# A change to a kernel

A Trainium2 kernel in raw Bass. Each change is traced through the code before it is run; then its result is given, and at the end why.

## The inputs

From the reference program:

~~~python
D_MODEL = 1024
BATCH = 1
SEQ = 512
DEPTH = 1
CHUNK = 64
D_MIX = D_MODEL
RET_WIDTH = D_MIX // 2
RET_HEADS = 4
RET_HEAD_DIM = RET_WIDTH // RET_HEADS
POOL_WIDTH = D_MIX - RET_WIDTH
POOL_WINDOWS = (2, 4, 8, 16)
POOL_GROUPS = len(POOL_WINDOWS)
POOL_GROUP_WIDTH = POOL_WIDTH // POOL_GROUPS
D_IN = 4 * RET_WIDTH + POOL_WIDTH
ROPE_BASE = 10000.0
N_EXPERTS = 32
TOP_K = 4
D_FF_EXPERT = D_MODEL
SWIGLU_LIMIT = 7.0
SWIGLU_ALPHA = 1.702
MOE_BLOCK = 128
EPS = 1e-6
kernel_name = "hybrid_retention_pool_moe_block"
_drawn_inputs = setup_inputs
def setup_inputs(seed: int = 0) -> dict:
    key = jax.random.key(seed)
    ks = jax.random.split(key, 16)
    f32 = jnp.float32
    L, E, D, F = DEPTH, N_EXPERTS, D_MODEL, D_FF_EXPERT
    return {
        "x": jax.random.normal(ks[0], (BATCH, SEQ, D), f32),
        "norm_mix_w": 1.0 + 0.02 * jax.random.normal(ks[1], (L, D), f32),
        "w_in": jax.random.normal(ks[2], (L, D, D_IN), f32) * D ** -0.5,
        "ret_norm_w": 1.0 + 0.02 * jax.random.normal(ks[3], (L, RET_WIDTH), f32),
        "w_pool": jax.random.normal(ks[4], (L, POOL_GROUPS, POOL_GROUP_WIDTH, POOL_GROUP_WIDTH), f32) * POOL_GROUP_WIDTH ** -0.5,
        "pool_scale": 1.0 + 0.02 * jax.random.normal(ks[5], (L, POOL_WIDTH), f32),
        "w_out": jax.random.normal(ks[6], (L, D_MIX, D), f32) * D_MIX ** -0.5,
        "norm_ffn_w": 1.0 + 0.02 * jax.random.normal(ks[7], (L, D), f32),
        "w_router": jax.random.normal(ks[8], (L, D, E), f32) * D ** -0.5,
        "b_router": 0.01 * jax.random.normal(ks[9], (L, E), f32),
        "w_gu": jax.random.normal(ks[10], (L, E, D, 2 * F), f32) * D ** -0.5,
        "b_gu": 0.02 * jax.random.normal(ks[11], (L, E, 2 * F), f32),
        "w_down": jax.random.normal(ks[12], (L, E, F, D), f32) * F ** -0.5,
        "b_down": 0.02 * jax.random.normal(ks[13], (L, E, D), f32),
        "norm_final_w": 1.0 + 0.02 * jax.random.normal(ks[14], (D,), f32),
    }
def setup_inputs(seed=0):
    import zlib
    import numpy as np
    out = dict(_drawn_inputs(seed))
    spreads = {}
    factors = {'ret_norm_w': 3.325, 'b_gu': 6.197, 'b_down': 7.044, 'norm_final_w': 2.87}
    for name, (base, spread) in spreads.items():
        noise = np.random.default_rng([zlib.crc32(name.encode()), seed]).standard_normal(out[name].shape)
        drawn = base * np.exp(spread * noise) if base else spread * noise
        out[name] = __import__('jax').numpy.asarray(drawn.astype(out[name].dtype))
    for name, factor in factors.items():
        out[name] = (out[name] * factor).astype(out[name].dtype)
    return out
~~~

## The kernel

This version passes the check below. Parts that the changes do not touch are left out, as marked.

~~~python
from contextlib import ExitStack
import concourse.bass as bass
from concourse import mybir
ALU = mybir.AluOpType
ACT = mybir.ActivationFunctionType
AX_X = mybir.AxisListType.X
F32 = mybir.dt.float32
BF16 = mybir.dt.bfloat16
F16 = mybir.dt.float16
I32 = mybir.dt.int32
U32 = mybir.dt.uint32
P = 128
CAP = 88
EPS = 1e-6
# ... lines 15 to 19 left out
SCALE_X = 16.0
SCALE_W = 32.0
SCALE_A = 64.0
UNSCALE = 1.0 / (SCALE_X * SCALE_W)
def build_program(nc, x, norm_mix_w, w_in, ret_norm_w, w_pool, pool_scale, w_out, norm_ffn_w, w_router,
                  b_router, w_gu, b_gu, w_down, b_down, norm_final_w, rope, decay, small, out):
    _, S, D = x.shape
    E = w_router.shape[2]
    F = w_down.shape[2]
    NT = S // P
    KD = D // P
    W = w_in.shape[2] // 5
    H = W // P
# ... lines 33 to 36 left out
    GU_CH = KD
    DN_CH = F // P // 2
    CH = GU_CH + DN_CH
    RAW = CH // 2
# ... lines 41 to 45 left out
    assert D == F and W == 512 and H == 4 and NT == 4 and GU_CH == 8 and S == 512 and PER * CAP <= 512 and CAP <= P - E
    y_rows = nc.dram_tensor("y_rows", [BLOCKS * FIRST, D], F32, kind="Internal").ap()
    with ExitStack() as ctx:
        def sb(name, shape, dt=F32):
            return ctx.enter_context(nc.sbuf_tensor(name, shape, dt))
        def sem(name):
            return ctx.enter_context(nc.semaphore(name))
        ring = sb("ring", [P, CH, SLOT])
        arena = sb("arena", [P, 24160])
# ... lines 55 to 58 left out
        x_sb = region(NT * D).rearrange("p (t d) -> p t d", t=NT)
        reg_h = region(KD * S)
        reg_vg = region(2048 + 2048 + 2560)
        reg_d = region(2048)
        reg_r = region(2048)
        reg_p = region(2112 + 1056 + 2048)
        hT = reg_h.bitcast(F16).rearrange("p (i k s) -> p i k s", i=2, k=KD)
        mixT = reg_h.rearrange("p (k s) -> p k s", k=KD)
        v_sb = reg_vg[:, 0:2048].rearrange("p (t c) -> p t c", t=NT)
# ... lines 68 to 74 stand in the diff
        rot = reg_r[:, 1024:2048].rearrange("p (b c) -> p b c", b=2)
        PADS = 16
        pT = reg_p[:, 0:2112].rearrange("p (g c) -> p g c", g=H)
        psum_a = reg_p[:, 2112:2112 + 528]
        psum_b = reg_p[:, 2640:2640 + 528]
# ... lines 80 to 82 left out
        bgu_raw = mixtok[:, 0, :]
        parts = reg_vg[:, 0:4096].bitcast(F16).rearrange("p (i t d) -> p i t d", i=2, t=NT)
        nf_row = reg_vg[:, 4096:5120]
        h2T = reg_d.rearrange("p (b k c) -> p b k c", b=2, k=KD)
        xn2 = reg_r.rearrange("p (b c) -> p b c", b=2)
        xT = reg_h[:, 0:KD * CAP].bitcast(F16).rearrange("p (i k c) -> p i k c", i=2, k=KD)
        actT = reg_h[:, 768:768 + KD * CAP].bitcast(F16).rearrange("p (i k c) -> p i k c", i=2, k=KD)
        act32 = reg_d[:, 0:PER * CAP].rearrange("p (b c) -> p b c", b=2)
        yT = reg_h[:, 1536:1536 + KD * CAP].rearrange("p (k c) -> p k c", k=KD)
# ... lines 92 to 99 left out
        def got(t):
            if t == 0:
                return reg_vg[:, 0:4096].rearrange("p (k d) -> p k d", k=TOP_K)
# ... lines 103 to 111 left out
        sm = sb("sm", [P, small.shape[1]])
        ident = sm[:, 0:128]
# ... lines 114 to 117 left out
        ranks = sm[:, 384:384 + RANKS]
        tri = sb("tri", [P, P], BF16)
        ones = sb("ones", [P, P], BF16)
        wp_sb = sb("wp_sb", [P, H, P])
        wr_sb = sb("wr_sb", [P, KD, E])
# ... lines 123 to 129 stand in the diff
        var = sb("var", [P, 16, 4])
        std = sb("std", [P, 16, 4])
        rstd = sb("rstd", [P, 16, 4])
        nwt = sb("nwt", [P, 4])
        logit = sb("logit", [P, NT, E])
        top8 = sb("top8", [P, NT, 8])
        idx8 = sb("idx8", [P, NT, 8], U32)
        idxf = sb("idxf", [P, NT, 8])
        negmax = sb("negmax", [P, NT])
        expo = sb("expo", [P, NT, TOP_K])
        esum = sb("esum", [P, NT])
        einv = sb("einv", [P, NT])
        gates = sb("gates", [P, NT, TOP_K])
        chosen = sb("chosen", [P, NT, E])
        chosen_b = sb("chosen_b", [P, NT, E], BF16)
        rank1 = sb("rank1", [P, E, NT])
        rank_row = sb("rank_row", [P, NT, E])
        passed_b = sb("passed_b", [P, NT, E])
        row_f = sb("row_f", [P, NT * TOP_K])
        row_u = sb("row_u", [P, NT * TOP_K], U32)
        fetch_gates = sb("fetch_gates", [P, NT, TOP_K])
        past_first = sb("past_first", [P, NT])
        count_i = sb("count_i", [P, E], I32)
        count_max = sb("count_max", [P, 1])
        count_max_i = sb("count_max_i", [P, 1], I32)
        ps = ctx.enter_context(nc.psum_tensor("ps", [P, 8, 512], F32))
        wide = [("z", n) for n in range(16)]
# ... lines 157 to 164 stand in the diff
            turned += [("h2", t, 0), ("h2", t, 1), ("log", t, 0), ("log", t, 1)]
        turned += [("h2", 3, 0), ("h2", 3, 1), ("log", 3, 0), ("pos", 0)]
        bank_of, turn_of = {}, {}
        for first, order in ((0, wide), (4, turned)):
            for n, key in enumerate(order):
                bank_of[key], turn_of[key] = first + n % 4, n // 4
        empty = {key for key in turned if key[0] == "log" and key[2] == 1}
        uses = [0] * 8
        for key in wide + turned:
# ... lines 174 to 177 left out
        def bank(key):
            return ps[:, bank_of[key], :]
        def take(pe, key):
            if turn_of[key]:
                pe.wait_ge(bank_free[bank_of[key]], turn_of[key])
        def emptied(eng, key):
            eng.wait_ge(bank_free[bank_of[key]], turn_of[key] + 1)
        def free(ins, key):
# ... lines 186 to 191 stand in the diff
        dec_loaded = sem("dec_loaded")
        norms_loaded = sem("norms_loaded")
        wpool_loaded = sem("wpool_loaded")
        router_loaded = sem("router_loaded")
        bgu_loaded = sem("bgu_loaded")
        rw_loaded = sem("rw_loaded")
        consts_made = sem("consts_made")
        bgu_turned = sem("bgu_turned")
        ss_ready = sem("ss_ready")
        std_ready = sem("std_ready")
        xn_ready = sem("xn_ready")
        x_turned = sem("x_turned")
        hT_ready = sem("hT_ready")
        z_done = sem("z_done")
        win_high = sem("win_high")
# ... lines 207 to 213 stand in the diff
        sig_gate = sem("sig_gate")
        silu_ready = sem("silu_ready")
        gate_ready = sem("gate_ready")
        pad_ready = sem("pad_ready")
        scores_done = sem("scores_done")
# ... lines 219 to 285 left out
        def win(c):
            return ring[:, WIN_RAW[c]:WIN_RAW[c] + 2, :].rearrange("p s c -> p (s c)")
        def win_split(c):
            return ring[:, WIN_SPLIT[c]:WIN_SPLIT[c] + 2, :].bitcast(F16)
        def win_half(a, half):
            return a[..., half * KD * W // 2:(half + 1) * KD * W // 2]
# ... lines 292 to 294 left out
        def load_chunk(sp, c, e):
            dst = ring[:, c % RAW, :]
# ... lines 297 to 299 left out
            src = w_down[0, bass.ds(e, 1), r:r + 2 * P, :].rearrange("a (j p) c -> p (a j) c", p=P)
# ... lines 301 to 328 left out
        MISC = ps[:, 6:8, :]
        GU = ps[:, 0:4, 0:PER * CAP]
        YT = ps[:, 4:6, 0:4 * CAP]
        def pe_gather(pe, i):
            for d in range(KD):
                o = (MISC if i == 0 else YT)[:, d // 4, (d % 4) * CAP:(d % 4 + 1) * CAP]
                for t in range(NT):
                    mm = pe.matmul(o, parts[:, i, t, d * P:(d + 1) * P], onehot[:, t, :],
                                   start=(t == 0), stop=(t == NT - 1), skip_group_check=True)
            return mm
        def product(pe, o, w, col, src, k, start, stop):
            for n, (i, j) in enumerate(((0, 0), (0, 1), (1, 0))):
                mm = pe.matmul(o, w[:, i, col:col + P], src[:, j, k, :], start=start and n == 0,
# ... lines 342 to 345 left out
        def pe_gu(pe, k, b):
            for j in range(PER):
                f = gu_tile(b, j)
                mm = product(pe, GU[:, b, j * CAP:(j + 1) * CAP], split_of(k), f * P, xT, k,
                             k == 0 and j == 0, k == KD - 1)
            return mm
        def pe_down(pe, f):
            for d in range(KD):
                mm = product(pe, YT[:, d // 4, (d % 4) * CAP:(d % 4 + 1) * CAP], split_of(GU_CH + f // 2),
                             (f % 2) * D + d * P, actT, f, f == 0 and d % 4 == 0, f == KD - 1)
            return mm
        def pe_turn_rows(pe):
            for d in range(KD):
                mm = pe.transpose(MISC[0:CAP, d // 4, (d % 4) * P:(d % 4 + 1) * P], yT[:, d, :], ident)
# ... lines 360 to 365 left out
        def act_xT(act, i):
            src = (MISC if i == 0 else YT)[:, :, 0:4 * CAP]
# ... lines 368 to 384 left out
        def act_ah(act, b):
            return act.activation(actT[:, 0, 2 * b:2 * b + 2, :].rearrange("p j c -> p (j c)"), act32[:, b % 2], ACT.Copy)
        def dve_al(dve, b):
            return dve.tensor_tensor(actT[:, 1, 2 * b:2 * b + 2, :].rearrange("p j c -> p (j c)"), act32[:, b % 2],
                                     actT[:, 0, 2 * b:2 * b + 2, :].rearrange("p j c -> p (j c)"), ALU.subtract)
        def act_sig(act, b):
            return act.activation(sig[:, b % 2], gub[:, b % 2, 0], ACT.Sigmoid, scale=ALPHA)
        def act_yT(act, half):
            return act.activation(yT[:, 4 * half:4 * half + 4, :].rearrange("p k c -> p (k c)"),
                                  YT[:, half, :], ACT.Copy, scale=1.0 / (SCALE_A * SCALE_W))
        def act_row(act, half, rows=y_row):
            return act.activation(rows[0:CAP, half * 512:(half + 1) * 512], MISC[0:CAP, half, :], ACT.Copy)
        def store_rows(act, row):
            return act.dma_start(y_rows[bass.ds(row, CAP), :], y_row[0:CAP, :])
        def further_blocks(eng, block, skip_block, setup=None):
            most = eng.value_load(count_max_i[0:1, 0:1], min_val=0, max_val=S)
            with eng.If(most > CAP):
                if setup:
                    setup()
                with eng.Fori(0, E) as e:
                    c = eng.value_load(count_i[0:1, bass.ds(e, 1)], min_val=0, max_val=S)
                    with eng.Fori(1, BLOCKS) as b:
                        with eng.If(c > b * CAP):
                            block(e, b, e * (BLOCKS - 1) + b)
                            eng.sem_inc(passed, 1)
# ... lines 410 to 413 left out
                eng.nop()
            with eng.Else():
                eng.nop()
            eng.nop()
            return most
# ... lines 419 to 427 stand in the diff
                elif c == 4:
                    sp.wait_ge(win_low, 3)
                    sp.wait_ge(win_pool_low, 1)
                sp.dma_start(win(c).rearrange("p (k c) -> p k c", k=KD), src).then_inc(win_loaded[c], 16)
                if c == 1:
                    sp.dma_start(reg_r[:, 0:1024], rope).then_inc(rope_loaded, 16)
                    sp.dma_start(reg_d, decay).then_inc(dec_loaded, 16)
                    sp.dma_start(rw_sb[:, :], ret_norm_w[0:1, :].to_broadcast([P, W])).then_inc(rw_loaded, 16)
                    sp.dma_start(wp_sb[:, :, :], w_pool[0].rearrange("g c d -> c g d")).then_inc(wpool_loaded, 16)
                    sp.dma_start(wr_sb[:, :, :], w_router[0].rearrange("(k p) e -> p k e", p=P)).then_inc(router_loaded, 16)
                    sp.dma_start(br_sb[:, :], b_router[0:1, :].to_broadcast([P, E])).then_inc(router_loaded, 16)
# ... lines 439 to 441 left out
            sp.wait_ge(win_low, 5)
            sp.dma_start(ring[:, 4:6, :].rearrange("p s (a c) -> p (s a) c", a=2),
                         w_out[0, W:2 * W, :].rearrange("(k p) c -> p k c", p=P)).then_inc(wout_loaded[1], 16)
            sp.wait_ge(z_done, 12)
            sp.dma_start(ring[:, 6:8, :].rearrange("p s (a c) -> p (s a) c", a=2),
                         w_out[0, 0:W, :].rearrange("(k p) c -> p k c", p=P)).then_inc(wout_loaded[0], 16)
            sp.wait_ge(win_low, 9)
            expert0((2, 3))
            sp.wait_ge(z_done, 20)
# ... lines 451 to 466 left out
            def one(e, b, n):
# ... lines 468 to 472 left out
            def skip():
                for s in range(RAW):
                    sp.sem_inc(more_loaded[s], 32)
            def clear():
                sp.wait_ge(zeros_ready, 1)
                sp.dma_start(y_rows[FIRST:BLOCKS * FIRST, :].rearrange("(n p) d -> p n d", p=P),
                             zeros.unsqueeze(1).to_broadcast([P, (BLOCKS - 1) * FIRST // P, D])).then_inc(cleared, 16)
# ... lines 480 to 486 left out
        def _(pool):
            pool.memset(ones[:, :], 1.0).then_inc(consts_made, 1)
            pool.memset(pT[:, :, 0:PADS], 0.0).then_inc(pad_ready, 1)
            pool.wait_ge(win_high, 4)
            pool.tensor_tensor(win_half(win_split(1)[:, 1], 1), win_half(win(1), 1), win_half(win_split(1)[:, 0], 1),
                               ALU.subtract).then_inc(win_pool_low, 1)
            pool.wait_ge(rw_loaded, 16)
            for t in range(NT):
                pool.wait_ge(silu_ready, t + 1)
                pool.tensor_tensor(gate_sb[:, t, :], gate_sb[:, t, :], rw_sb[:, :], ALU.mult).then_inc(gate_ready, 1)
            step = 0
            pool.wait_ge(pad_ready, 1)
            for n, g in enumerate(reversed(range(H))):
                emptied(pool, ("z", 16 + n))
                src = pT[:, g, :]
# ... lines 502 to 504 left out
                while w < WINDOWS[g]:
                    dst = psum_a if src is not psum_a else psum_b
                    pool.tensor_tensor(dst[:, w:PADS + S], src[:, w:PADS + S], src[:, 0:PADS + S - w], ALU.add)\
                        .then_inc(pool_step, 1)
                    pool.memset(dst[:, 0:w], 0.0).then_inc(pool_step, 1)
                    step += 2
                    pool.wait_ge(pool_step, step)
                    src = dst
                    w *= 2
                pool.tensor_tensor(src[:, PADS:2 * PADS], src[:, PADS:2 * PADS], corr[:, g, :], ALU.mult)\
# ... lines 515 to 541 left out
                            .then_inc(got_rows[n], 16)
            with pool.If(most > CAP):
                pool.wait_ge(cleared, 32)
                fetch(y_rows)
            with pool.Else():
                fetch(y_rows[0:FIRST - CAP, :])
# ... lines 548 to 558 stand in the diff
                norms[0] += 1
                act.wait_ge(ss_ready, r + 1)
                act.activation(std[:, r, 0:width], ss[:, r, 0:width], ACT.Sqrt, bias=eps_t[:, :], scale=1.0 / n)\
                    .then_inc(std_ready, 1)
            def first_norm(t):
                act.wait_ge(x_loaded[t], 16)
                if t >= 2:
                    act.wait_ge(x_turned, t - 1)
# ... lines 567 to 582 stand in the diff
                        act.wait_ge(win_scaled, 1)
                        act.activation(win_half(win_split(c)[:, 0], half), win_half(win(c), half), ACT.Copy)\
                            .then_inc(win_high, 1)
# ... lines 586 to 602 stand in the diff
                ins = act.activation(dst, bank(("qk", n)).rearrange("p (h c) -> p h c", h=H), ACT.Copy)
                free(ins, ("qk", n))
            def gate_sig(t):
                act.wait_ge(z_done, 8 + t + 1)
                act.activation(gate_sb[:, t, :], bank(("z", 8 + t)), ACT.Sigmoid, scale=UNSCALE).then_inc(sig_gate, 1)
            qk(0)
            qk(1)
            high_win(2)
            for n in range(2, 6):
                qk(n)
            high_win(3)
            gate_sig(0)
            qk(6)
            gate_sig(1)
            qk(7)
            gate_sig(2)
            gate_sig(3)
            high_win(4)
            for t in range(NT):
                act.wait_ge(z_done, 12 + t + 1)
                ins = act.activation(v_sb[:, t, :], bank(("z", 12 + t)), ACT.Copy, scale=UNSCALE)
                free(ins, ("z", 12 + t))
            for h in range(H):
                act.wait_ge(pv_done, h + 1)
                for j in range(NT):
                    ins = act.activation(mixtok[:, h, j * P:(j + 1) * P], bank(("pv", h))[:, j * P:(j + 1) * P],
                                         ACT.Square, accum_out=ss[:, 4 + h, j:j + 1])
                ins.then_inc(ss_ready, 1)
                root(NT, P)
                if h == H - 1:
                    act.dma_start(nf_row, norm_ffn_w[0:1, :].to_broadcast([P, D])).then_inc(nf_loaded, 16)
                act.wait_ge(z_done, 16 + h + 1)
                act.wait_ge(pad_ready, 1)
                ins = act.activation(pT[:, H - 1 - h, PADS:PADS + S], bank(("z", 16 + h)), ACT.Copy, scale=UNSCALE)
                free(ins, ("z", 16 + h))
            for h in range(H):
                act.wait_ge(mix_turned, h + 1)
# ... lines 640 to 646 stand in the diff
                free(ins, ("pool", n))
            def norm2(t):
                act.wait_ge(x2_ready, t + 1)
                if t >= 2:
                    act.wait_ge(h2_turned, t - 1)
                    act.wait_ge(parts_ready, t - 1)
                act.activation(xn2[:, t % 2], x_sb[:, t, :], ACT.Square, accum_out=ss[:, 8 + t, 0:1])\
                    .then_inc(ss_ready, 1)
                root(1, D)
            def high_part(t):
                act.wait_ge(xn2_ready, t + 1)
                act.activation(parts[:, 0, t, :], xn2[:, t % 2], ACT.Copy, scale=SCALE_X).then_inc(hi_ready, 1)
            def turned_h2(t):
# ... lines 660 to 662 left out
                for i in range(2):
                    ins = act.activation(h2T[:, t % 2, 4 * i:4 * i + 4, :].rearrange("p k c -> p (k c)"),
                                         bank(("h2", t, i)), ACT.Copy)
                    free(ins, ("h2", t, i))
# ... lines 667 to 676 left out
            def first_high(c):
                act.wait_ge(slot_loaded[c], 16)
                act.wait_ge(*((z_done, 20), (scores_done, 16), (out_done, 8))[c // 2])
# ... lines 680 to 703 left out
            act.dma_start(fin_w, norm_final_w.rearrange("(a d) -> a d", a=1).to_broadcast([P, D])).then_inc(tail_loaded, 16)
# ... lines 705 to 754 left out
            act.activation(wgT, ps[:, 0, :], ACT.Copy).then_inc(wgT_ready, 1)
# ... lines 756 to 763 left out
            def one(e, b, n):
# ... lines 765 to 784 left out
                act.wait_ge(more["turned"], n)
# ... lines 786 to 791 left out
            def skip():
                act.sem_inc(more["high"], CH)
                act.sem_inc(more["sig"], GB)
                act.sem_inc(more["ah"], GB)
                for k in ("xT", "yT", "row"):
                    act.sem_inc(more[k], 2)
                act.sem_inc(more["stored"], 16)
            further_blocks(act, one, skip, last_stored)
            for t in range(NT):
                act.wait_ge(acc_ready, 2 * t + 2)
                act.activation(o_row[:, t, :], x_sb[:, t, :], ACT.Square, accum_out=ss[:, 12 + t, 0:1])\
                    .then_inc(ss_ready, 1)
                root(1, D)
# ... lines 805 to 814 stand in the diff
                    if k % 4 == 0:
                        take(pe, ("x", t, k // 4))
                    mm = pe.transpose(bank(("x", t, k // 4))[:, (k % 4) * P:(k % 4 + 1) * P],
                                      xn1[:, t % 2, k * P:(k + 1) * P], ident)
                mm.then_inc(x_turned, 1)
            def z(n):
                c = min(n // 4, 4)
# ... lines 822 to 831 stand in the diff
                        else:
                            col = k * W + (H - 1 - (n - 16)) * P
# ... lines 834 to 840 stand in the diff
                for h in range(H):
                    mm = pe.transpose(bank(("qk", n))[:, h * P:(h + 1) * P], rot[:, n % 2, h * P:(h + 1) * P], ident)
                mm.then_inc(qk_turned, 1)
            def scores(h):
                for i in range(NT):
                    take(pe, ("s", h, i))
                    emptied(pe, ("qk", 7))
                    emptied(pe, ("qk", 6))
                    pe.matmul(bank(("s", h, i))[:, 0:S - i * P], kT[:, h, i * P:(i + 1) * P], qT[:, h, i * P:S],
                              start=True, stop=True).then_inc(scores_done, 1)
            def pv(h):
                pe.wait_ge(sT_ready, NT * (h + 1))
                for t in range(NT):
                    emptied(pe, ("z", 12 + t))
                take(pe, ("pv", h))
                for j in range(NT):
                    for i in range(j + 1):
                        off = 4 * i - i * (i - 1) // 2
                        mm = pe.matmul(bank(("pv", h))[:, j * P:(j + 1) * P],
                                       sT[:, h % 2, (off + j - i) * P:(off + j - i + 1) * P],
                                       v_sb[:, i, h * P:(h + 1) * P], start=(i == 0), stop=(i == j))
# ... lines 862 to 873 stand in the diff
            turn_qk(7)
            z(10)
            pe.wait_ge(dec_loaded, 16)
            scores(0)
            z(11)
# ... lines 879 to 886 left out
            for h in range(H):
                pe.wait_ge(mixtok_ready, h + 1)
                take(pe, ("mix", h))
                for j in range(NT):
                    mm = pe.transpose(bank(("mix", h))[:, j * P:(j + 1) * P], mixtok[:, h, j * P:(j + 1) * P], ident)
                mm.then_inc(mix_turned, 1)
            pe.wait_ge(wpool_loaded, 16)
            for n, g in enumerate(reversed(range(H))):
                pe.wait_ge(pooled_ready, n + 1)
                take(pe, ("pool", n))
                pe.matmul(bank(("pool", n)), wp_sb[:, g, :], pT[:, g, PADS:PADS + S], start=True, stop=True)\
                    .then_inc(pool_done, 1)
            for h in range(H):
                emptied(pe, ("mix", h))
            for c in range(2):
                pe.wait_ge(wout_loaded[c], 16)
            def project(m):
                t, half = m // 2, m % 2
                take(pe, ("out", m))
                for k in range(KD):
                    if m == 0 and k == H:
                        for n in range(H):
                            emptied(pe, ("pool", n))
                    mm = pe.matmul(bank(("out", m)), mixT[:, k, t * P:(t + 1) * P],
                                   wout(k)[:, half * 512:(half + 1) * 512], start=(k == 0), stop=(k == KD - 1))
                mm.then_inc(out_done, 1)
            def turn_h2(t):
                pe.wait_ge(xn2_ready, t + 1)
                for k in range(KD):
                    if k % 4 == 0:
                        take(pe, ("h2", t, k // 4))
                    mm = pe.transpose(bank(("h2", t, k // 4))[:, (k % 4) * P:(k % 4 + 1) * P],
                                      xn2[:, t % 2, k * P:(k + 1) * P], ident)
                mm.then_inc(h2_turned, 1)
            def route(t):
                emptied(pe, ("h2", t, 0))
                emptied(pe, ("h2", t, 1))
                pe.wait_ge(router_loaded, 32)
                take(pe, ("log", t, 0))
                for k in range(KD):
                    mm = pe.matmul(bank(("log", t, 0))[:, 0:E], h2T[:, t % 2, k, :], wr_sb[:, k, :],
                                   start=(k == 0), stop=(k == KD - 1))
                mm.then_inc(logits_done, 1)
            for t in range(NT):
                project(2 * t)
                if t >= 1:
                    turn_h2(t - 1)
                project(2 * t + 1)
                if t >= 1:
                    route(t - 1)
            turn_h2(3)
            route(3)
            take(pe, ("pos", 0))
            pe.wait_ge(consts_made, 3)
            pe.wait_ge(chosen_ready, NT)
            pos = bank(("pos", 0))
            for t in range(NT + 1):
                for i in range(min(t + 1, NT)):
                    mm = pe.matmul(pos[:, t * E:(t + 1) * E], (tri if i == t else ones)[:, :], chosen_b[:, i, :],
                                   start=(i == 0), stop=(i == min(t, NT - 1)))
            mm.then_inc(pos_done, 1)
            def gather(e, i):
# ... lines 949 to 958 left out
            def expert(e, first=False, last=False):
# ... lines 960 to 962 left out
                for k in range(KD):
                    split_done(pe, e, k)
                    for b in range(GB):
                        mm = pe_gu(pe, k, b)
                        if k == KD - 1:
                            mm.then_inc(gu_done, 1)
                    if k < KD - 1:
                        mm.then_inc(chunk_used, 1)
# ... lines 971 to 977 left out
                for f in range(KD):
# ... lines 979 to 983 left out
                    mm = pe_down(pe, f)
                    if f % 2 == 1 and f < KD - 1:
                        mm.then_inc(chunk_used, 1)
                    elif f == KD - 1:
                        mm.then_inc(y_done, 1)
# ... lines 989 to 994 left out
            for t in range(NT):
                mm = pe.transpose(ps[:, 0, t * P:(t + 1) * P], wg[:, t, :], ident)
            mm.then_inc(wg_turned, 1)
# ... lines 998 to 1003 left out
            def one(e, b, n):
# ... lines 1005 to 1008 left out
                for k in range(KD):
                    pe.wait_ge(more["low"], CH * (n - 1) + k + 1)
                    for i in range(GB):
                        mm = pe_gu(pe, k, i)
                    mm.then_inc(more["used"], 1)
                for f in range(KD):
# ... lines 1015 to 1017 left out
                    mm = pe_down(pe, f)
                    if f % 2 == 1:
                        mm.then_inc(more["used"], 1)
                pe.wait_ge(more["yT"], 2 * n)
                pe_turn_rows(pe).then_inc(more["turned"], 1)
                pe.wait_ge(more["stored"], 16 * n)
            def skip():
                pe.sem_inc(more["gathered"], 2)
                pe.sem_inc(more["used"], CH)
                pe.sem_inc(more["turned"], 1)
            further_blocks(pe, one, skip, last_stored)
# ... lines 1029 to 1036 left out
        def _(dve):
            steps = [0]
            def step(ins):
                ins.then_inc(dve_step, 1)
                steps[0] += 1
                dve.wait_ge(dve_step, steps[0])
            def inverse_root(r, width, n):
                dve.wait_ge(ss_ready, r + 1)
                v, y, w = var[:, r, 0:width], rstd[:, r, 0:width], nwt[:, 0:width]
                step(dve.tensor_scalar(v, ss[:, r, 0:width], 1.0 / n, EPS, ALU.mult, ALU.add))
                dve.wait_ge(std_ready, r + 1)
                step(dve.reciprocal(y, std[:, r, 0:width]))
                step(dve.tensor_tensor(w, y, y, ALU.mult))
                step(dve.scalar_tensor_tensor(w, w, -0.5, v, ALU.mult, ALU.mult))
                step(dve.scalar_tensor_tensor(y, w, 1.5, y, ALU.add, ALU.mult))
# ... lines 1052 to 1102 stand in the diff
                if n >= 2:
                    dve.wait_ge(qk_turned, n - 1)
                    dve.wait_ge(rot_ready, n - 1)
                zz = bank(("z", n)).rearrange("p (h c) -> p h c", h=H)
                dst = rot[:, n % 2].rearrange("p (h c) -> p h c", h=H)
                tmp = sT[:, n % 2, 0:512].rearrange("p (h c) -> p h c", h=H)
                cb = rope_c[:, t, :].unsqueeze(1).to_broadcast([P, H, P])
                sb_ = rope_s[:, t, :].unsqueeze(1).to_broadcast([P, H, P])
                dve.tensor_tensor(dst, zz, cb, ALU.mult)
                dve.tensor_tensor(tmp[:, :, 0:64], zz[:, :, 64:128], sb_[:, :, 0:64], ALU.mult)
                ins = dve.tensor_tensor(tmp[:, :, 64:128], zz[:, :, 0:64], sb_[:, :, 64:128], ALU.mult)
                free(ins, ("z", n))
                emptied(dve, ("z", n))
                dve.tensor_tensor(dst, dst, tmp, ALU.add).then_inc(rot_ready, 1)
            def silu(t):
                dve.wait_ge(sig_gate, t + 1)
                ins = dve.scalar_tensor_tensor(gate_sb[:, t, :], bank(("z", 8 + t)), UNSCALE, gate_sb[:, t, :],
                                               ALU.mult, ALU.mult)
                free(ins, ("z", 8 + t))
                emptied(dve, ("z", 8 + t))
                dve.sem_inc(silu_ready, 1)
            def decayed(h):
# ... lines 1125 to 1127 left out
                for i in range(NT):
                    n = S - i * P
                    dve.wait_ge(scores_done, NT * h + i + 1)
                    ins = dve.tensor_tensor(sT[:, h % 2, off:off + n], bank(("s", h, i))[:, 0:n], dec[:, h, 0:n], ALU.mult)
                    free(ins, ("s", h, i))
                    off += n
                emptied(dve, ("s", h, 3))
                dve.sem_inc(sT_ready, NT)
            def head_norm(h):
                inverse_root(4 + h, NT, P)
                dve.wait_ge(gate_ready, NT)
                for j in range(NT):
                    ins = dve.scalar_tensor_tensor(
                        mixtok[:, h, j * P:(j + 1) * P], bank(("pv", h))[:, j * P:(j + 1) * P], rstd[:, 4 + h, j:j + 1],
                        gate_sb[:, j, h * P:(h + 1) * P], ALU.mult, ALU.mult)
                free(ins, ("pv", h))
                emptied(dve, ("pv", h))
                dve.sem_inc(mixtok_ready, 1)
# ... lines 1146 to 1151 stand in the diff
            dve.wait_ge(rot_ready, 8)
            low_win(3, 0)
            silu(0)
            low_win(3, 1)
            silu(1)
# ... lines 1157 to 1160 left out
            low_win(4, 0)
            low_win(4, 1)
            def pooled(n):
# ... lines 1164 to 1166 left out
                dve.scalar_tensor_tensor(pT[:, g, PADS:PADS + S], s[:, PADS:PADS + S], 1.0 / WINDOWS[g],
                                         pT[:, g, PADS:PADS + S], ALU.mult, ALU.subtract).then_inc(pooled_ready, 1)
# ... lines 1169 to 1178 left out
            def residual(t):
                for half in range(2):
                    m = 2 * t + half
                    dve.wait_ge(out_done, m + 1)
                    xs = x_sb[:, t, half * 512:(half + 1) * 512]
                    ins = dve.tensor_tensor(xs, bank(("out", m)), xs, ALU.add)
# ... lines 1185 to 1187 left out
                dve.sem_inc(x2_ready, 1)
            def normed(t):
# ... lines 1190 to 1192 left out
                dve.scalar_tensor_tensor(xn2[:, t % 2], x_sb[:, t, :], rstd[:, 8 + t, 0:1], nf_row,
                                         ALU.mult, ALU.mult).then_inc(xn2_ready, 1)
            def low_part(t):
                dve.wait_ge(hi_ready, t + 1)
                dve.scalar_tensor_tensor(parts[:, 1, t, :], xn2[:, t % 2], SCALE_X, parts[:, 0, t, :],
                                         ALU.mult, ALU.subtract).then_inc(parts_ready, 1)
# ... lines 1199 to 1202 left out
            def choose(t):
# ... lines 1204 to 1206 left out
                ins = dve.tensor_tensor(logit[:, t, :], bank(("log", t, 0))[:, 0:E], br_sb[:, :], ALU.add)
# ... lines 1208 to 1216 left out
                dve.tensor_scalar(negmax[:, t:t + 1], top8[:, t, 0:1], -1.0, None, ALU.mult).then_inc(top_ready, 1)
# ... lines 1218 to 1236 left out
            ins = dve.tensor_copy(count_max_i[:, :], count_max[:, :])
            step(ins)
            ins = dve.tensor_tensor(rank_row[:, :, :], rank1[:, :, :].rearrange("p e t -> p t e"),
# ... lines 1240 to 1242 left out
            dve.sem_inc(counts_ready, 1)
            def rows_and_gates():
# ... lines 1245 to 1268 left out
                dve.sem_inc(routed, 1)
# ... lines 1270 to 1324 left out
            def one(e, b, n):
# ... lines 1326 to 1349 left out
            def skip():
                dve.sem_inc(more["onehot"], 1)
                dve.sem_inc(more["low"], CH)
                dve.sem_inc(more["prod"], 2 * GB)
                for k in ("biased", "glu", "act32", "act"):
                    dve.sem_inc(more[k], GB)
            further_blocks(dve, one, skip, last_stored)
            dve.wait_ge(tail_loaded, 32)
            def add_row(t, k):
                dve.wait_ge(got_rows[t * TOP_K + k], 16)
                ins = dve.scalar_tensor_tensor(x_sb[:, t, :], got(t)[:, k, :], fetch_gates[:, t, k:k + 1],
# ... lines 1361 to 1367 left out
            def finish(t):
                inverse_root(12 + t, 1, D)
                dve.scalar_tensor_tensor(o_row[:, t, :], x_sb[:, t, :], rstd[:, 12 + t, 0:1], fin_w,
                                         ALU.mult, ALU.mult).then_inc(out_ready, 1)
# ... lines 1372 to 1386 left out
    half = P // 2
# ... lines 1388 to 1430 left out
~~~

## The check

Each version is built for the chip and then run in the instruction-level simulator with its race detector on. The run must end, and the outputs must be finite and agree with the reference within bounds. A version can fail by a data race, a semaphore race, a deadlock, NaN or inf, wrong values, a read of memory that it has not written, or a refusal by the build. The simulator fills memory that was never written with NaN and refuses most reads of bytes that still belong to an earlier tile. The race detector takes semaphore waits and drains, with what follows from them, as order. Queue order serves between TensorE's matmuls and transposes, except in the row-tile case below; on another engine it does not order a compute instruction's write after an earlier compute instruction's read, whatever the distance. It also counts as data races, when nothing orders them, two engines on one PSUM bank and 32-partition quadrant, reads included; two matmuls from different row tiles of one tiling mode into one bank and quadrant; and two Pool instructions in which different Q7 cores both read or both write the same 16 partitions, the cores being counted from each operand's start partition. A wait on an engine's compute instruction covers its earlier compute instructions. Most reads of SBUF or PSUM bytes last written under another tensor's name are refused, padding included.

## Change 1, to the kernel above

~~~diff
--- before.py
+++ after.py
@@ -68,7 +68,7 @@
         gate_sb = reg_vg[:, 2048:4096].rearrange("p (t c) -> p t c", t=NT)
         sT = reg_vg[:, 4096:6656].rearrange("p (b c) -> p b c", b=2)
         xn1 = reg_vg[:, 0:2048].rearrange("p (b c) -> p b c", b=2)
-        h32 = reg_vg[:, 2048:4096].rearrange("p (b k c) -> p b k c", b=2, k=KD)
+        nm_row = reg_vg[:, 2048:3072]
         dec = reg_d.rearrange("p (h c) -> p h c", h=H)
         rope_c = reg_r[:, 0:512].rearrange("p (t c) -> p t c", t=NT)
         rope_s = reg_r[:, 512:1024].rearrange("p (t c) -> p t c", t=NT)
@@ -123,7 +123,6 @@
         br_sb = sb("br_sb", [P, E])
         rw_sb = sb("rw_sb", [P, W])
         bguT = sb("bguT", [P, E, NF])
-        nm_w = sb("nm_w", [P, KD])
         ps_w = sb("ps_w", [P, H])
         eps_t = sb("eps_t", [P, 1])
         ss = sb("ss", [P, 16, 4])
@@ -157,8 +156,8 @@
         for h in range(H):
             wide += [("pv", h), ("z", 16 + h)]
         wide += [("pool", g) for g in range(H)] + [("out", m) for m in range(2 * NT)]
-        turned = [("bgu", j) for j in range(4)] + [("x", t, i) for t in range(NT) for i in range(2)]
-        turned += [("qk", n) for n in range(8)]
+        turned = [("x", t, i) for t in range(NT) for i in range(2)]
+        turned += [("qk", n) for n in range(2)] + [("bgu", j) for j in range(4)] + [("qk", n) for n in range(2, 8)]
         turned += [("s", h, i) for h in range(H) for i in range(NT)]
         turned += [("mix", h) for h in range(H)]
         for t in range(NT - 1):
@@ -186,6 +185,7 @@
             ins.then_inc(bank_free[bank_of[key]], 1)
         x_loaded = [sem(f"x_loaded{t}") for t in range(NT)]
         win_loaded = [sem(f"win_loaded{c}") for c in range(5)]
+        win0_loaded = sem("win0_loaded")
         wout_loaded = [sem(f"wout_loaded{c}") for c in range(2)]
         small_loaded = sem("small_loaded")
         rope_loaded = sem("rope_loaded")
@@ -207,7 +207,8 @@
         win_low = sem("win_low")
         win_scaled = sem("win_scaled")
         win_pool_low = sem("win_pool_low")
-        h32_ready = sem("h32_ready")
+        root_table = sem("root_table")
+        nm_loaded = sem("nm_loaded")
         h_high = sem("h_high")
         rot_ready = sem("rot_ready")
         qk_turned = sem("qk_turned")
@@ -419,9 +420,19 @@
         block = ctx.enter_context(nc.Block())
         @block.sync
         def _(sp):
-            for t in range(NT):
+            def load_x(t):
                 sp.dma_start(x_sb[:, t, :], xt_d[:, t, :]).then_inc(x_loaded[t], 16)
-            for c in range(5):
+            def load_win0(half):
+                src = w_in[0, half * D // 2:(half + 1) * D // 2, 0:W].rearrange("(k p) c -> p k c", p=P)
+                dst = win_half(win(0), half).rearrange("p (k c) -> p k c", k=KD // 2)
+                sp.dma_start(dst, src).then_inc(win_loaded[0] if half else win0_loaded, 16)
+            load_x(0)
+            load_win0(0)
+            load_x(1)
+            load_win0(1)
+            load_x(2)
+            load_x(3)
+            for c in range(1, 5):
                 src = w_in[0, :, win_cols[c] * W:(win_cols[c] + 1) * W].rearrange("(k p) c -> p k c", p=P)
                 if c == 3:
                     sp.wait_ge(win_low, 2)
@@ -548,11 +559,14 @@
             pool.nop()
         @block.scalar
         def _(act):
+            act.dma_start(nm_row, norm_mix_w[0:1, :].to_broadcast([P, D])).then_inc(nm_loaded, 16)
             act.dma_start(sm[:, :], small).then_inc(small_loaded, 16)
-            with nc.allow_non_contiguous_dma(reason="1024 weights, one on each partition and tile"):
-                act.dma_start(nm_w[:, :], norm_mix_w[0].rearrange("(k p) -> p k", p=P)).then_inc(norms_loaded, 16)
+            act.dma_start(bgu_raw[:, :], b_gu[0].rearrange("e (q c) -> (e q) c", q=4)).then_inc(bgu_loaded, 16)
+            with nc.allow_non_contiguous_dma(reason="512 weights, one on each partition and group"):
                 act.dma_start(ps_w[:, :], pool_scale[0].rearrange("(g p) -> p g", p=P)).then_inc(norms_loaded, 16)
-            act.dma_start(bgu_raw[:, :], b_gu[0].rearrange("e (q c) -> (e q) c", q=4)).then_inc(bgu_loaded, 16)
+            act.wait_ge(consts_made, 2)
+            act.activation(std[:, 15, 0:1], eps_t[:, :], ACT.Sqrt).then_inc(root_table, 1)
+            act.wait_ge(root_table, 1)
             norms = [0]
             def root(width, n):
                 r = norms[0]
@@ -567,16 +581,19 @@
                 act.activation(xn1[:, t % 2], x_sb[:, t, :], ACT.Square, accum_out=ss[:, t, 0:1]).then_inc(ss_ready, 1)
                 root(1, D)
             def turned_h(t):
-                act.wait_ge(h32_ready, t + 1)
-                act.activation(hT[:, 0, :, t * P:(t + 1) * P], h32[:, t % 2], ACT.Copy, scale=SCALE_X)\
-                    .then_inc(h_high, 1)
+                act.wait_ge(x_turned, t + 1)
+                for i in range(2):
+                    act.activation(hT[:, 0, 4 * i:4 * i + 4, t * P:(t + 1) * P],
+                                   bank(("x", t, i)).rearrange("p (k c) -> p k c", k=4), ACT.Copy, scale=SCALE_X)\
+                        .then_inc(h_high, 1)
             def high_win(c):
-                act.wait_ge(win_loaded[c], 16)
+                if c > 0:
+                    act.wait_ge(win_loaded[c], 16)
                 if c == 2 or c == 3:
                     act.wait_ge(z_done, 4 * (c - 1))
                 elif c == 4:
                     act.wait_ge(win_low, 7)
-                for half in range(2):
+                for half in (0, 1):
                     if c == 1 and half == 1:
                         act.activation(win_half(win(c), half), win_half(win(c), half), ACT.Copy, scale=SCALE_W)\
                             .then_inc(win_scaled, 1)
@@ -586,17 +603,21 @@
                         continue
                     act.activation(win_half(win_split(c)[:, 0], half), win_half(win(c), half), ACT.Copy,
                                    scale=SCALE_W).then_inc(win_high, 1)
-            act.wait_ge(consts_made, 3)
+            def high_win0(half):
+                act.wait_ge(win_loaded[0] if half else win0_loaded, 16)
+                act.activation(win_half(win_split(0)[:, 0], half), win_half(win(0), half), ACT.Copy,
+                               scale=SCALE_W).then_inc(win_high, 1)
             first_norm(0)
             first_norm(1)
+            high_win0(0)
             turned_h(0)
-            high_win(0)
             first_norm(2)
             turned_h(1)
+            high_win0(1)
             first_norm(3)
-            high_win(1)
             turned_h(2)
             turned_h(3)
+            high_win(1)
             def qk(n):
                 act.wait_ge(qk_turned, n + 1)
                 dst = (qT if n < 4 else kT)[:, :, (n % 4) * P:(n % 4 + 1) * P]
@@ -640,7 +661,7 @@
                 act.wait_ge(z_done, 20)
                 ins = act.activation(mixT[:, h, :], bank(("mix", h)), ACT.Copy)
                 free(ins, ("mix", h))
-            act.wait_ge(norms_loaded, 32)
+            act.wait_ge(norms_loaded, 16)
             for n, g in enumerate(reversed(range(H))):
                 act.wait_ge(pool_done, n + 1)
                 ins = act.activation(mixT[:, H + g, :], bank(("pool", n)), ACT.Copy, scale=ps_w[:, g:g + 1])
@@ -805,10 +826,11 @@
         @block.tensor
         def _(pe):
             pe.wait_ge(small_loaded, 16)
-            pe.wait_ge(bgu_loaded, 16)
-            for j in range(4):
-                take(pe, ("bgu", j))
-                pe.transpose(bank(("bgu", j))[:, 0:P], bgu_raw[:, j * P:(j + 1) * P], ident).then_inc(bgu_turned, 1)
+            def turn_bgu():
+                pe.wait_ge(bgu_loaded, 16)
+                for j in range(4):
+                    take(pe, ("bgu", j))
+                    pe.transpose(bank(("bgu", j))[:, 0:P], bgu_raw[:, j * P:(j + 1) * P], ident).then_inc(bgu_turned, 1)
             def turn_x(t):
                 pe.wait_ge(xn_ready, t + 1)
                 for k in range(KD):
@@ -822,10 +844,10 @@
                 pe.wait_ge(win_low, 2 * c + (2 if c == 0 else 1))
                 if c == 1:
                     pe.wait_ge(win_pool_low, 1)
-                if n < 4:
-                    pe.wait_ge(hT_ready, n + 1)
                 take(pe, ("z", n))
-                for k in range(KD):
+                half_k(n, c, range(KD)).then_inc(z_done, 1)
+            def half_k(n, c, ks):
+                for k in ks:
                     for step, (i, j) in enumerate(((0, 0), (0, 1), (1, 0))):
                         if c < 4:
                             lhsT, rhs = hT[:, i, k, (n % 4) * P:(n % 4 + 1) * P], win_split(c)[:, j, k * W:(k + 1) * W]
@@ -834,7 +856,17 @@
                             lhsT, rhs = win_split(c)[:, i, col:col + P], hT[:, j, k, :]
                         mm = pe.matmul(bank(("z", n)), lhsT, rhs, start=(k == 0 and step == 0),
                                        stop=(k == KD - 1 and step == 2))
-                mm.then_inc(z_done, 1)
+                return mm
+            def first_z(n, half):
+                if half == 0:
+                    pe.wait_ge(hT_ready, 2 * n + 1)
+                    take(pe, ("z", n))
+                pe.wait_ge(win_low, half + 1)
+                if half == 1:
+                    pe.wait_ge(hT_ready, 2 * n + 2)
+                mm = half_k(n, 0, range(4 * half, 4 * half + 4))
+                if half == 1:
+                    mm.then_inc(z_done, 1)
             def turn_qk(n):
                 pe.wait_ge(rot_ready, n + 1)
                 take(pe, ("qk", n))
@@ -862,12 +894,22 @@
                 mm.then_inc(pv_done, 1)
             turn_x(0)
             turn_x(1)
-            for n in range(8):
+            first_z(0, 0)
+            turn_x(2)
+            first_z(1, 0)
+            turn_x(3)
+            first_z(0, 1)
+            first_z(1, 1)
+            first_z(2, 0)
+            first_z(2, 1)
+            turn_qk(0)
+            first_z(3, 0)
+            first_z(3, 1)
+            turn_qk(1)
+            turn_bgu()
+            for n in range(4, 8):
                 z(n)
-                if n < 2:
-                    turn_x(n + 2)
-                else:
-                    turn_qk(n - 2)
+                turn_qk(n - 2)
             z(8)
             turn_qk(6)
             z(9)
@@ -1052,51 +1094,45 @@
             dve.memset(eps_t[:, :], EPS).then_inc(consts_made, 1)
             dve.wait_ge(small_loaded, 16)
             dve.tensor_copy(tri[:, :], tri_f).then_inc(consts_made, 1)
-            dve.wait_ge(norms_loaded, 32)
-            def turned_h(t):
-                dve.wait_ge(x_turned, t + 1)
+            def low_h(t):
                 for i in range(2):
-                    ins = dve.tensor_tensor(
-                        h32[:, t % 2, 4 * i:4 * i + 4, :], bank(("x", t, i)).rearrange("p (k c) -> p k c", k=4),
-                        nm_w[:, 4 * i:4 * i + 4].unsqueeze(2).to_broadcast([P, 4, P]), ALU.mult)
+                    dve.wait_ge(h_high, 2 * t + i + 1)
+                    ins = dve.scalar_tensor_tensor(
+                        hT[:, 1, 4 * i:4 * i + 4, t * P:(t + 1) * P],
+                        bank(("x", t, i)).rearrange("p (k c) -> p k c", k=4), SCALE_X,
+                        hT[:, 0, 4 * i:4 * i + 4, t * P:(t + 1) * P], ALU.mult, ALU.subtract)
                     free(ins, ("x", t, i))
-                emptied(dve, ("x", t, 0))
-                emptied(dve, ("x", t, 1))
-                dve.sem_inc(h32_ready, 1)
-            def low_h(t):
-                dve.wait_ge(h_high, t + 1)
-                dve.scalar_tensor_tensor(hT[:, 1, :, t * P:(t + 1) * P], h32[:, t % 2], SCALE_X,
-                                         hT[:, 0, :, t * P:(t + 1) * P], ALU.mult, ALU.subtract).then_inc(hT_ready, 1)
+                    emptied(dve, ("x", t, i))
+                    dve.sem_inc(hT_ready, 1)
             def low_win(c, half):
                 dve.wait_ge(win_high, 2 * c + half + 1)
                 dve.scalar_tensor_tensor(win_half(win_split(c)[:, 1], half), win_half(win(c), half), SCALE_W,
                                          win_half(win_split(c)[:, 0], half), ALU.mult, ALU.subtract).then_inc(win_low, 1)
-            for t in range(NT):
-                if t == 2:
-                    low_h(0)
-                    low_win(0, 0)
-                    low_win(0, 1)
+            def first_norm(t):
                 inverse_root(t, 1, D)
-                dve.tensor_scalar(xn1[:, t % 2], x_sb[:, t, :], rstd[:, t, 0:1], None, ALU.mult).then_inc(xn_ready, 1)
                 if t == 0:
-                    for j in range(4):
-                        dve.wait_ge(bgu_turned, j + 1)
-                        dst = bguT[:, :, :].rearrange("p e (ql b qh r) -> p e qh ql b r", ql=2, b=2, qh=2)[
-                            :, :, :, :, j // 2, j % 2]
-                        ins = dve.tensor_copy(dst, bank(("bgu", j))[:, 0:P].rearrange(
-                            "p (e qh ql) -> p e qh ql", e=E, qh=2))
-                        free(ins, ("bgu", j))
-                if t >= 3:
-                    low_h(t - 2)
-                if t >= 1:
-                    if t >= 3:
-                        dve.wait_ge(hT_ready, t - 2)
-                    turned_h(t - 1)
-            low_h(NT - 2)
+                    dve.wait_ge(nm_loaded, 16)
+                dve.scalar_tensor_tensor(xn1[:, t % 2], x_sb[:, t, :], rstd[:, t, 0:1], nm_row,
+                                         ALU.mult, ALU.mult).then_inc(xn_ready, 1)
+            first_norm(0)
+            first_norm(1)
+            low_win(0, 0)
+            low_h(0)
+            first_norm(2)
+            low_h(1)
+            low_win(0, 1)
+            first_norm(3)
+            low_h(2)
+            low_h(3)
             low_win(1, 0)
-            dve.wait_ge(hT_ready, NT - 2)
-            turned_h(NT - 1)
-            low_h(NT - 1)
+            def turned_bgu():
+                for j in range(4):
+                    dve.wait_ge(bgu_turned, j + 1)
+                    dst = bguT[:, :, :].rearrange("p e (ql b qh r) -> p e qh ql b r", ql=2, b=2, qh=2)[
+                        :, :, :, :, j // 2, j % 2]
+                    ins = dve.tensor_copy(dst, bank(("bgu", j))[:, 0:P].rearrange(
+                        "p (e qh ql) -> p e qh ql", e=E, qh=2))
+                    free(ins, ("bgu", j))
             def rotate(n):
                 t = n % 4
                 dve.wait_ge(z_done, n + 1)
@@ -1146,6 +1182,8 @@
             dve.wait_ge(rope_loaded, 16)
             for n in range(8):
                 rotate(n)
+                if n == 1:
+                    turned_bgu()
                 if n in (3, 4):
                     low_win(2, n - 3)
             dve.wait_ge(dec_loaded, 16)
~~~

### Trace

1. The diff, in order.
 - `h32` (reg_vg 2048:4096) becomes `nm_row` (2048:3072), and `nm_w` goes.
 - In `turned`, the four `bgu` keys move behind `x` and `qk` 0 and 1.
 - New semaphores: `win0_loaded`, `root_table`, `nm_loaded`. `h32_ready` goes.
 - SP interleaves x tiles with two halves of w_in chunk 0.
 - ACT reorders its DMAs, waits `consts_made` at 2, and runs an early Sqrt into `std[:, 15, 0:1]`. `turned_h` reads PSUM and increments `h_high` twice per tile. `high_win0` splits by half. The wait on `norms_loaded` drops to 16.
 - PE gets `turn_bgu`, `half_k` and `first_z`, and a new order.
 - DVE gets a new `low_h`, `first_norm` and `turned_bgu`, and a new order.

2. `nm_row`: the ACT queue loads it and DVE waits `nm_loaded` 16 in `first_norm(0)`, before the read of `nm_row`. Its bytes are next written by `gate_sig(0)`, behind z_done 9. PE reaches that count after `turn_x(3)`, hence after xn_ready 4, which is the last `nm_row` read. `xn1` occupies 0:2048, disjoint from it. The `scalar_tensor_tensor` with a [P,1] scalar and two SBUF inputs is legal on DVE. No fault here.

3. Bank rotation: `turned` starts with 8 x keys at indices 0 to 7, then qk0 on bank 4, qk1 on bank 5, bgu0..3 on banks 6, 7, 4, 5, and qk2 on bank 6. The prefix is still 20 keys, so later banks keep their numbers. PE takes them in that order: qk0, qk1, the four bgu, qk2. bgu2 on bank 4 waits bank_free 3, which the ACT copy `qk(0)` supplies. DVE frees bgu0 after bgu_turned 1. Each count has one possible supplier.

4. Can ACT and DVE meet on one x bank? ACT reads bank ("x", t, 0) and increments h_high to 2t+1, and DVE waits `2 * t + i + 1` before it reads that bank. ACT is then on ("x", t, 1), a different bank. DVE frees after both reads, so PE's next write is ordered behind ACT too. For t=3, the last value is h_high 8, and hT_ready ends at 8. The split closes.

5. Start-up by hand. ACT: norm 0, norm 1, high 0 half 0 (win_high 1), turned_h(0), norm 2, turned_h(1), high half 1 (2), norm 3, turned_h(2), turned_h(3), high_win(1). DVE: norms 0 and 1, low_win(0,0) giving win_low 1, low_h(0) giving hT_ready 2, norm 2, low_h(1), low_win(0,1) giving win_low 2, norm 3, low_h(2), low_h(3), low_win(1,0) giving 3.
 PE: turn_x(0), turn_x(1), first_z(0,0) on hT_ready 1 and win_low 1, then turn_x(2) on xn_ready 3. first_z(1,0) needs hT_ready 3, turn_x(3) needs xn_ready 4, first_z(0,1) needs win_low 2. ACT's norm 3 needs x_turned 2 only. turned_h(2) needs x_turned 3, which needs no later ACT work. There is no cycle.

6. Matmul groups: z0 is on bank 0 and z1 on bank 1. first_z(0,0) covers k 0..3 with start at k=0, and first_z(0,1) covers k 4..7 with stop at the end. Between them only other banks are written, so the `has_written` bits of bank 0 stay, as the Trainium skill's PSUM page confines a clearing to one bank. z_done counts 1..4 come in order of n: z0, z1, z2, z3. z(4) needs win_low 3 and win_pool_low 1, both supplied independently of it.

7. Chunk 0 halves: rows 0:512 go into half 0 under `win0_loaded`, rows 512:1024 into half 1 under `win_loaded[0]`. Each has one DMA of 16. The half of `win(0)` is k 0..3, matching columns k*W. high_win0 waits the fitting semaphore. WIN_RAW and WIN_SPLIT are left out, so slot disjointness is not recomputed. win_high numbering 1, 2, then 3, 4 for chunk 1 agrees with `low_win` and Pool's wait of 4.

8. `bgu_raw` lives in `mixtok[:, 0, :]`, whose definition is left out. PE reads it before z(4), and ACT's Square into mixtok waits pv_done, later on PE. DVE's `turned_bgu` follows rotate(1), and PE's `turn_bgu` needs only rot_ready 2 beforehand. No cycle.

9. `consts_made`. Printed increments: Pool `memset(ones...)` +1; DVE `memset(eps_t...)` +1; DVE `tensor_copy(tri...)` +1 after small_loaded. PE waits 3, consistent with a total of three, and ACT formerly also waited 3. Now there is `act.wait_ge(consts_made, 2)`. Which increments can bring it to 2? Pool and DVE have no wait between them here. Either {ones, eps} arrives, or, with Pool late, {eps, tri}.
 By value, eps_t is written in both cases, because tri's increment follows eps's on DVE. The read of `eps_t` would thus hold good data. But the wait can be met by different increments: the third one, either ones or tri, has no ordering against ACT's wait. ACT sends nothing back to Pool or DVE before those increments. That is the form the check describes as a semaphore race, and it exists on every schedule, since no edge fixes which two come first.

10. Could another line fix the order? Pool's memset of ones is its first printed instruction, without a wait. DVE's tri copy waits `small_loaded`, a DMA that ACT itself issues earlier, before its own wait, so it may land either side of it. Some of DVE's opening lines fall outside the hunk, yet no printed line connects it to Pool. Nothing closes the question.

11. Remaining places. `root_table` has one increment and one wait. `std[:, 15, 0:1]` is rewritten by the last root much later, behind ACT's wait on `root_table`. `norms_loaded` now has one DMA of 16 and one wait of 16. DVE's removed `norms_loaded` wait guarded only `nm_w`.

12. Weighing: data flow, banks and counts close. The partial wait at 2 on a three-increment semaphore fed by two unordered engines stays open, and is met near the start of the program. The forecast is a report of a semaphore race on `consts_made`, although the values would be right.

Verdict before the run: it fails with a semaphore race (chance of passing: 12 in 100).

### Result

The version failed with a semaphore race.

~~~text
SemaphoreRace: DVE (I-5236) increments semaphore 128:consts_made from 2 to 3 and is not ordered after Activation (I-624)'s wait for it >= 2, which can be met by Pool (I-373) (incremented it to 1) and also by this update: on hardware the wait may pass after either.
~~~

## Trying a fix

Step 9 of the trace found this fault. The message's Pool update to 1 is the `ones` memset and DVE's update from 2 to 3 is the `tri` copy; neither is ordered against ACT's wait for 2. The wait must count all three updates, as PE's `consts_made` wait does.

~~~diff
--- before.py
+++ after.py
@@ -565,5 +565,5 @@
             with nc.allow_non_contiguous_dma(reason="512 weights, one on each partition and group"):
                 act.dma_start(ps_w[:, :], pool_scale[0].rearrange("(g p) -> p g", p=P)).then_inc(norms_loaded, 16)
-            act.wait_ge(consts_made, 2)
+            act.wait_ge(consts_made, 3)
             act.activation(std[:, 15, 0:1], eps_t[:, :], ACT.Sqrt).then_inc(root_table, 1)
             act.wait_ge(root_table, 1)
~~~

At 3 the wait needs every printed increment, so no update remains that it did not count, and `eps_t` is written by then. The DMA behind `small_loaded`, which the `tri` copy needs, is issued by ACT before this wait, so no cycle forms. The early Sqrt and the new order stay. The risk is a second fault in the reordered start-up that the first report hid, or a use of the semaphore in a left-out line. Chance of passing: 86 in 100.

The patched version passed the check.

The run confirms that a wait at 3 clears the report and hides no second fault in the simulator; the patched version was not run on a chip. It cures the fault with more order than needed: the early Sqrt now also waits for the `tri` copy, behind `small_loaded`, and for Pool's `ones`. "The wait must count all three updates" is too strong: the read needs only `eps_t`, so a semaphore of the memset's own would also serve.

## Why change 1 failed

The check decides by this rule: an increment that a wait for at least a count did not count is safe if it is ordered after the wait, or after the increments that the wait counted. Here either of two increments could be the one left over, and neither order existed. The old wait for 3 took the full total, so none was left over.

The code indicates that a chip would not be harmed. Any two of the three increments include one from DVE. The `tri` increment follows the memset on DVE, whose queue the Trainium skill's TensorE page calls strict FIFO, so `eps_t` is written first. The printed read behind ACT's wait needs only `eps_t`, and `consts_made` is not reset in the printed lines. Not run on a chip.

The trace in hindsight. The trace's forecast was right, for the right cause. Step 9 decided it by listing both sets of increments that reach 2, and step 10 by finding no edge between Pool and DVE.

False: step 5, "ACT's norm 3 needs x_turned 2 only"; it also waits `x_loaded[t]` for tile 3. Step 8, "needs only rot_ready 2 beforehand"; `turn_bgu` also waits `bgu_loaded` 16, and its third and fourth transposes take banks 4 and 5 at turn 3, after ACT's copies `qk(0)` and `qk(1)`. Step 9, "ACT sends nothing back to Pool or DVE"; its DMA raises `small_loaded`, on which DVE waits, as step 10 states. That DMA is issued before ACT's wait, so it orders no increment after the wait. Step 9 also says that the check describes this form; the check only names a semaphore race, and the rule stands above.

Steps 7 and 8 left `WIN_RAW`, `WIN_SPLIT` and the `mixtok` placement open; the patched version keeps them and passes in the simulator.

To carry over. When a wait stands below the total of a semaphore whose increments are not all ordered among themselves, list every set of increments that can reach its value. If more than one can, and the remaining increment is ordered neither after the wait nor after the increments it counted, the checker reports a race even where the data is ready.
